# A change to a kernel

A Trainium2 kernel in Tile. Each change is traced through the code before it is run; then its result is given, and at the end why.

## The inputs

From the reference program:

~~~python
D_MODEL = 1024
BATCH = 1
SEQ = 256
DEPTH = 2
HEAD_DIM = 64
ATTN_SCALE = HEAD_DIM ** -0.5
SWA_HEADS = D_MODEL // 128
SWA_KV_HEADS = SWA_HEADS // 4
SWA_GROUP = SWA_HEADS // SWA_KV_HEADS
SWA_WINDOW = 128
SWA_BLOCK = 128
SC_WIDTH = D_MODEL // 2
SC_KSIZE = 3
MOBA_HEADS = D_MODEL // 128
MOBA_BLOCK = 256
MOBA_TOPK = 3
MOBA_QCHUNK = 32
N_ALIBI_HEADS = SWA_HEADS + MOBA_HEADS
FFN_HIDDEN = -(-8 * D_MODEL // (3 * 256)) * 256
ALPHA = (2 * DEPTH) ** 0.25
BETA = (8 * DEPTH) ** -0.25
LN_EPS = 1e-5
A_Q = SWA_HEADS * HEAD_DIM
A_KV = SWA_KV_HEADS * HEAD_DIM
C_QKV = MOBA_HEADS * HEAD_DIM
PROJ_SIZES = (A_Q, A_KV, A_KV,
              SC_WIDTH, SC_WIDTH, SC_WIDTH,
              C_QKV, C_QKV, C_QKV,
              D_MODEL, D_MODEL, D_MODEL)
PROJ_SPLITS = tuple(int(s) for s in np.cumsum(PROJ_SIZES)[:-1])
PROJ_WIDTH = int(sum(PROJ_SIZES))
kernel_name = 'hybrid_swa_shortconv_moba_deepnorm'
_drawn_inputs = setup_inputs
def setup_inputs(seed: int = 0) -> dict:
    key = jax.random.key(seed)
    ks = jax.random.split(key, 16)
    f32 = jnp.float32
    nrm = lambda k, shape, s: jax.random.normal(k, shape, f32) * s
    L = DEPTH
    br_in = SWA_HEADS * HEAD_DIM
    return {
        'x': jax.random.normal(ks[0], (BATCH, SEQ, D_MODEL), f32),
        'w_in': nrm(ks[1], (L, D_MODEL, PROJ_WIDTH), D_MODEL ** -0.5),
        'attn_sinks': nrm(ks[2], (L, SWA_HEADS), 0.5),
        'conv_w': nrm(ks[3], (L, SC_KSIZE, SC_WIDTH), SC_KSIZE ** -0.5),
        'w_branch_a': nrm(ks[4], (L, br_in, D_MODEL), br_in ** -0.5 * BETA),
        'w_branch_b': nrm(ks[5], (L, SC_WIDTH, D_MODEL), SC_WIDTH ** -0.5 * BETA),
        'w_branch_c': nrm(ks[6], (L, MOBA_HEADS * HEAD_DIM, D_MODEL), (MOBA_HEADS * HEAD_DIM) ** -0.5 * BETA),
        'w_out': nrm(ks[7], (L, D_MODEL, D_MODEL), D_MODEL ** -0.5 * BETA),
        'ln1_g': 1.0 + nrm(ks[8], (L, D_MODEL), 0.02),
        'ln1_b': nrm(ks[9], (L, D_MODEL), 0.02),
        'w_ffn_gate': nrm(ks[10], (L, D_MODEL, FFN_HIDDEN), D_MODEL ** -0.5 * BETA),
        'w_ffn_up': nrm(ks[11], (L, D_MODEL, FFN_HIDDEN), D_MODEL ** -0.5 * BETA),
        'w_ffn_down': nrm(ks[12], (L, FFN_HIDDEN, D_MODEL), FFN_HIDDEN ** -0.5 * BETA),
        'ln2_g': 1.0 + nrm(ks[13], (L, D_MODEL), 0.02),
        'ln2_b': nrm(ks[14], (L, D_MODEL), 0.02),
    }
def setup_inputs(seed=0):
    import zlib
    import numpy as np
    out = dict(_drawn_inputs(seed))
    spreads = {}
    factors = {'attn_sinks': 8.0}
    for name, (base, spread) in spreads.items():
        noise = np.random.default_rng([zlib.crc32(name.encode()), seed]).standard_normal(out[name].shape)
        drawn = base * np.exp(spread * noise) if base else spread * noise
        out[name] = jnp.asarray(drawn.astype(out[name].dtype))
    for name, factor in factors.items():
        out[name] = (out[name] * factor).astype(out[name].dtype)
    return out
~~~

## The kernel

This version passes the check below.

~~~python
from contextlib import ExitStack
import numpy as np
import concourse.bass as bass
import concourse.tile as tile
from concourse import mybir
from concourse._compat import with_exitstack
FT = mybir.dt.float32
FR = mybir.dt.float32r
AF = mybir.ActivationFunctionType
OP = mybir.AluOpType
AX = mybir.AxisListType
ENG = mybir.EngineType
P = 128
D = 1024
S = 256
L = 2
KD = D // P
FF = 2816
NF = FF // P
HD = 64
PIECE = 2048
CHUNK = 1024
RING = 4
RAWS = 3
N_IN, N_BR, N_OUT, N_FF, N_DN = 27, 6, 4, NF, NF // 2
PER_LAYER = N_IN + N_BR + N_OUT + N_FF + N_DN
F_A = 12
ALPHA = (2 * L) ** 0.25
LN_EPS = 1e-5
FAR = 1.0e30
def slope(i):
    return float(np.float32(2.0 ** (-8.0 * (i + 1.0) / 16)))
class Task:
    def __init__(self, ops, ready, due, then):
        self.ops, self.ready, self.due, self.then = list(ops), ready, due, then
    @property
    def done(self):
        return not self.ops
class Plan:
    HOP = 0.06
    def __init__(self):
        self.pe = 0.0
        self.free = {"A": 0.0, "V": 0.0, "G": 0.0}
        self.tasks = []
    def add(self, ops, ready=None, due=4.0, then=None):
        ready = self.pe if ready is None else ready
        t = Task(ops, ready + self.HOP, ready + due, then)
        self.tasks.append(t)
        return t
    def step(self, until):
        best = None
        for t in self.tasks:
            start = max(t.ready, self.free[t.ops[0][0]])
            if best is None or (start, t.due) < best[0]:
                best = (start, t.due), t
        if best is None or best[0][0] > until:
            return False
        start, t = best[0][0], best[1]
        engine, cost, emit = t.ops.pop(0)
        emit()
        self.free[engine] = start + cost
        t.ready = start + cost + self.HOP
        if t.done:
            self.tasks.remove(t)
            if t.then:
                t.then(t)
        return True
    def run(self):
        while self.step(self.pe):
            pass
    def finish(self, *tasks):
        for t in tasks:
            while not t.done:
                assert self.step(1e9)
            self.pe = max(self.pe, t.ready)
def pe_time(cols):
    return cols / 2400 + 0.0025
def dve(n):
    return "V", 0.07 + n * 0.00104
def fast(n):
    return "V", 0.07 + n * 0.00052
def act(n, extra=0.0):
    return "A", 0.07 + n * 0.00083 + extra
@with_exitstack
def trunk(ctx: ExitStack, tc: tile.TileContext, x, xt, w, sinks, conv, ln, out):
    nc = tc.nc
    pool = lambda name, bufs, **k: ctx.enter_context(tc.tile_pool(name=name, bufs=bufs, **k))
    const = pool("const", 1)
    raws = pool("raws", RAWS)
    wts = pool("wts", RING)
    keep = pool("keep", 1)
    work = pool("work", 2)
    ps = pool("ps", 4, space=bass.MemoryType.PSUM)
    ctx.enter_context(tc.manual_schedule(engines={ENG.PE, ENG.DVE, ENG.Activation}))
    T = Plan()
    place = {}
    for l in range(L):
        place[l * PER_LAYER + N_IN + N_BR + N_OUT - 1] = "A"
        place[l * PER_LAYER + N_IN + N_BR + N_OUT] = "B"
        place[l * PER_LAYER + PER_LAYER - 1] = "B"
    total = L * PER_LAYER
    slots = [0.0] * RING
    spare, ready, chunks, raw, landed, rawfree = {}, {}, {}, {}, {}, {}
    pos = {"load": 0, "split": 0, "take": 0}
    def load(cuts=1):
        j = pos["load"]
        if j >= total:
            return
        pos["load"] += 1
        raw[j] = raws.tile([P, PIECE], FT, name="raw")
        n = PIECE // cuts
        for c in range(cuts):
            nc.sync.dma_start(raw[j][:, c * n:(c + 1) * n], w[j][:, c * n:(c + 1) * n])
        landed[j] = max(landed.get(j - 1, 2.5), rawfree.get(j - RAWS, 0.0) + 2.0) + 3.0
        open_splits()
    def open_splits():
        while pos["split"] < pos["load"]:
            j = pos["split"]
            if j in place:
                if place[j] not in spare:
                    return
                t = spare.pop(place[j])
                both = keep.tile([P, 2, PIECE], FR, tag=place[j], name="w" + place[j])
                ready[j] = both[:, 0, :], both[:, 1, :]
            else:
                if not slots:
                    return
                t = slots.pop(0)
                ready[j] = wts.tile([P, PIECE], FR, name="wh"), wts.tile([P, PIECE], FR, name="wl")
            pos["split"] += 1
            split_piece(j, max(t, landed[j]))
    def split_piece(j, t, n=CHUNK):
        wh, wl = ready[j]
        def parts(s):
            return [act(n) + (lambda: nc.scalar.activation(wh[:, s], raw[j][:, s], AF.Copy),),
                    dve(n) + (lambda: nc.vector.tensor_sub(wl[:, s], raw[j][:, s], wh[:, s].bitcast(FT)),)]
        def last(task):
            rawfree[j] = task.ready
            load()
        need = T.pe + 5.2 * (j - pos["take"])
        ss = [slice(c, c + n) for c in range(0, PIECE, n)]
        chunks[j] = [T.add(parts(s), t, max(need - t, 0.0) + 0.001 * i, last if s.stop == PIECE else None)
                     for i, s in enumerate(ss)]
    def take():
        j = pos["take"]
        pos["take"] += 1
        T.run()
        T.finish(*chunks.pop(j))
        return j
    def drop(j):
        if j in place:
            spare[place[j]] = T.pe
        else:
            slots.append(T.pe)
        del ready[j]
        open_splits()
    waiting, rounds = [], []
    busy = [0]
    def later(task, fn):
        waiting.append((task, fn))
    def settled(task):
        return task is None or task.done and task.ready <= T.pe
    def tick(force=False):
        while True:
            T.run()
            go = [e for e in waiting if force or settled(e[0])]
            if go:
                waiting.remove(go[0])
                if go[0][0] is not None:
                    T.finish(go[0][0])
                go[0][1]()
            elif rounds and not busy[0] and (force or settled(rounds[0][0]())):
                busy[0] += 1
                when, fn = rounds.pop(0)
                if when() is not None:
                    T.finish(when())
                fn()
                if not force:
                    return
            else:
                return
    banks = {"mm": [], "o": []}
    def bank(shape, tag, name):
        t = ps.tile(shape, FT, tag=tag, name=name)
        if len(banks[tag]) >= 4:
            for task in banks[tag].pop(0):
                T.finish(task)
        banks[tag].append([])
        return t, banks[tag][-1]
    def mm(acc, a, b, start, stop, passes=1):
        nc.tensor.matmul(acc, a, b, start=start, stop=stop)
        T.pe += pe_time(passes * int(np.prod(b.shape[1:])))
    ident = const.tile([P, P], FT)
    nc.gpsimd.memset(ident, 0.0)
    nc.gpsimd.affine_select(out=ident, in_=ident, compare_op=OP.not_equal, fill=1.0, base=0,
                            pattern=[[-1, P]], channel_multiplier=1)
    half = const.tile([P, 1], FT)
    nc.gpsimd.memset(half, -0.5)
    warm = const.tile([P, 1], FT)
    nc.scalar.activation(warm, half, AF.Copy)
    def turn(src, n):
        tp, users = bank([P, n, P], "o", "tp")
        for i in range(n):
            nc.tensor.transpose(tp[:, i, :], src(i), ident)
            T.pe += pe_time(2 * P)
        return tp, users
    def halve(dst, src, n):
        return [act(n) + (lambda: nc.scalar.activation(dst[0], src, AF.Copy),),
                dve(n) + (lambda: nc.vector.tensor_sub(dst[1], src, dst[0].bitcast(FT)),)]
    def copy(dst, src, n):
        return [act(n) + (lambda: nc.scalar.activation(dst, src, AF.Copy),)]
    def mul(dst, a, b, n):
        return [dve(n) + (lambda: nc.vector.tensor_mul(dst, a, b),)]
    def after(users, *args, **k):
        users.append(T.add(*args, **k))
        return users[-1]
    xx = keep.tile([P, KD, 2, S], FR, name="xx")
    xk = [xx[:, k] for k in range(KD)]
    xs = keep.tile([P, KD, S], FT, tag="z", name="xs")
    for c in range(4):
        nc.scalar.dma_start(xs[:, 2 * c:2 * c + 2, :], xt[:, 2 * c:2 * c + 2, :])
    first = []
    for c in range(4):
        k2 = slice(2 * c, 2 * c + 2)
        first.append(T.add(halve((xx[:, k2, 0, :], xx[:, k2, 1, :]), xs[:, k2, :], 512), 3.0 + c, 0.0))
    load(cuts=4)
    load(cuts=2)
    load()
    xtok = keep.tile([P, 2, D], FT, name="xtok")
    for h in range(2):
        nc.scalar.dma_start(xtok[:, h, :], x[h * P:(h + 1) * P, :])
    cw = const.tile([P, L, 12], FT)
    nc.scalar.dma_start(cw, conv)
    sk = const.tile([P, L, 8], FT)
    nc.scalar.dma_start(sk, sinks.partition_broadcast(P))
    sk8 = const.tile([P, L, 8], FT)
    nc.gpsimd.tensor_scalar_mul(sk8, sk, 8.0)
    far_c = const.tile([P, 3, P], FT)
    far_w = const.tile([P, 3, P], FT)
    nc.gpsimd.iota(far_c[:, 0, :], pattern=[[-1, P]], base=0, channel_multiplier=1,
                   allow_small_or_imprecise_dtypes=True)
    nc.gpsimd.iota(far_c[:, 1:3, :], pattern=[[-1, 2 * P]], base=P, channel_multiplier=1,
                   allow_small_or_imprecise_dtypes=True)
    for i in (0, 2):
        nc.gpsimd.affine_select(out=far_c[:, i, :], in_=far_c[:, i, :], compare_op=OP.is_ge, fill=FAR,
                                base=0, pattern=[[-1, P]], channel_multiplier=1)
    nc.gpsimd.tensor_copy(far_w, far_c)
    nc.gpsimd.affine_select(out=far_w[:, 1, :], in_=far_w[:, 1, :], compare_op=OP.is_gt, fill=FAR,
                            base=0, pattern=[[1, P]], channel_multiplier=-1)
    def duo(j):
        return [t.rearrange("p (m k c) -> p m k c", m=2, k=KD) for t in ready[j]]
    def tokens(acc, wv, k, h, src, first, last):
        wh, wl = wv
        t = slice(h * P, (h + 1) * P)
        mm(acc, src[k][:, 0, t], wh, first, False)
        mm(acc, src[k][:, 0, t], wl, False, False)
        mm(acc, src[k][:, 1, t], wh, False, last)
    def gather(dst, acc):
        low = work.tile([P, S], FT, name="low", bufs=3)
        return copy(low, acc[:, 1, :], S) + [
            dve(S) + (lambda: nc.vector.tensor_add(dst, acc[:, 0, :], low),)]
    def whole(done):
        j = take()
        wh, wl = duo(j)
        for m in range(2):
            acc, users = bank([P, 2, S], "mm", "acc")
            for k in range(KD):
                mm(acc, wh[:, m, k, :], xk[k], k == 0, False)
                mm(acc[:, 1, :], wl[:, m, k, :], xk[k][:, 0, :], False, k == KD - 1)
            if m:
                drop(j)
            done(m, acc, users)
            tick()
    def half_pair(js, h, last):
        acc, users = bank([P, 2, 2, P], "mm", "hp")
        for n in range(2):
            if len(js) == n:
                js.append(take())
            wv = duo(js[n])
            for k in range(KD):
                tokens(acc[:, n, :, :], [t[:, :, k, :] for t in wv], k, h, xk, k == 0, k == KD - 1)
            if last:
                drop(js[n])
            T.run()
        return acc, users
    def attend(q, kt, qp, v, vsel, far, slopes, sink, dst, when):
        los = [slice(a * HD, (a + 1) * HD) for a in range(2)]
        pr, pts, tasks = [], [], []
        def soft(a, st, t, s):
            def top():
                nc.vector.tensor_reduce(st[:, 0:1], t[:, 0, :], axis=AX.X, op=OP.max)
                nc.vector.tensor_reduce(st[:, 1:2], t[:, 1:3, :], axis=AX.XY, op=OP.max)
                if sink is not None:
                    nc.vector.tensor_scalar(st[:, 2:4], st[:, 0:2], sink[1][a], -0.125, op0=OP.max, op1=OP.mult)
                else:
                    nc.vector.tensor_scalar_mul(st[:, 2:4], st[:, 0:2], -0.125)
            def power():
                nc.scalar.activation(t[:, 0, :], t[:, 0, :], AF.Exp, bias=st[:, 2:3], scale=0.125,
                                     accum_out=st[:, 4:5])
                nc.scalar.activation(t[:, 1:3, :], t[:, 1:3, :], AF.Exp, bias=st[:, 3:4], scale=0.125,
                                     accum_out=st[:, 5:6])
                if sink is not None:
                    nc.scalar.activation(st[:, 6:8], st[:, 2:4], AF.Exp, bias=sink[0][a], scale=1.0)
            def scale():
                if sink is not None:
                    nc.vector.tensor_add(st[:, 4:6], st[:, 4:6], st[:, 6:8])
                nc.vector.reciprocal(st[:, 6:8], st[:, 4:6])
                nc.vector.tensor_scalar_mul(t[:, 0, :], t[:, 0, :], st[:, 6:7])
                nc.vector.tensor_scalar_mul(t[:, 1:3, :], t[:, 1:3, :], st[:, 7:8])
            return [
                dve(384) + (lambda: nc.vector.scalar_tensor_tensor(t, far, -8.0 * slopes[a], s,
                                                                   op0=OP.mult, op1=OP.add),),
                dve(520) + (top,), act(384, 0.6) + (power,), dve(520) + (scale,)]
        def scores():
            ss = [bank([P, 3, P], "o", "s") for a in range(2)]
            for a in range(2):
                mm(ss[a][0][:, 1:3, :], q[los[a], qp, P:S], kt[a][los[a], 0:S], True, True, 4)
            for a in range(2):
                mm(ss[a][0][:, 0, :], q[los[a], qp, 0:P], kt[a][los[a], 0:P], True, True, 4)
            for a in range(2):
                st = work.tile([P, 8], FT, name="st", bufs=4)
                pr.append(work.tile([P, 3, P], FT, tag="prob", name="prob", bufs=4))
                tasks.append(after(ss[a][1], soft(a, st, pr[a], ss[a][0])))
            later(tasks[-1], turned)
        def turned():
            T.finish(*tasks)
            for a in range(2):
                tp, users = turn(lambda i: pr[a][:, i, :], 3)
                pts.append(work.tile([P, 3, P], FT, name="pt"))
                tasks.append(after(users, copy(pts[a], tp, 384)))
            later(tasks[-1], mixed)
        def mixed():
            T.finish(*tasks)
            yp, users = bank([P, S], "o", "yp")
            for a in range(2):
                nc.tensor.matmul(yp[los[a], :], v[:, 0, vsel[a]], pts[a][:, 0:2, :], start=True, stop=False)
            for a in range(2):
                nc.tensor.matmul(yp[los[a], P:S], v[:, 1, vsel[a]], pts[a][:, 2, :], start=False, stop=True)
            T.pe += pe_time(4 * 384)
            at["y"].append(after(users, halve(dst, yp, S), due=8.0))
            busy[0] -= 1
        rounds.append((when, scores))
    def norm(acc, h, g, b):
        r = xtok[:, h, :]
        stats = work.tile([P, 2, 6], FT, name="stats")
        mv = work.tile([P, 4], FT, name="mv")
        cs = [slice(c * 512, c * 512 + 512) for c in range(2)]
        def add(c):
            rc, (ac, users) = r[:, cs[c]], acc[h][c]
            return after(users, [
                dve(512) + (lambda: nc.vector.scalar_tensor_tensor(rc, rc, ALPHA, ac, op0=OP.mult, op1=OP.add),),
                dve(512) + (lambda: nc.vector.bn_stats(stats[:, c, :], rc),)], due=0.0)
        def spread():
            nc.vector.bn_aggr(mv[:, 0:2], stats)
            nc.vector.tensor_scalar_add(mv[:, 2:3], mv[:, 1:2], LN_EPS)
        def apply(c):
            rc = r[:, cs[c]]
            return [
                dve(512) + (lambda: nc.vector.scalar_tensor_tensor(rc, rc, mv[:, 0:1], g[:, cs[c]],
                                                                   op0=OP.subtract, op1=OP.mult),),
                dve(512) + (lambda: nc.vector.scalar_tensor_tensor(rc, rc, mv[:, 3:4], b[:, cs[c]],
                                                                   op0=OP.mult, op1=OP.add),)]
        def rest():
            one, two = apply(0), apply(1)
            return [dve(100) + (spread,),
                    ("G", 0.55, lambda: nc.gpsimd.tensor_tensor(mv[:, 3:4], mv[:, 2:3], half, op=OP.pow))], one, two
        return add, rest
    def renew(h, c):
        r = xtok[:, h, :]
        t = slice(h * P, (h + 1) * P)
        tp, users = turn(lambda i: r[:, (c * 4 + i) * P:(c * 4 + i + 1) * P], 4)
        k4 = slice(c * 4, c * 4 + 4)
        after(users, halve((xx[:, k4, 0, t], xx[:, k4, 1, t]), tp, 512), due=0.0)
        fresh.append(users[-1])
    fresh = []
    def project(src, pieces, held, l, i, last, jobs):
        gb = keep.tile([P, 2, D], FT, tag="z", name="gb")
        g, b = gb[:, 0, :], gb[:, 1, :]
        nc.gpsimd.dma_start(g, ln[l, i].partition_broadcast(P))
        nc.gpsimd.dma_start(b, ln[l, i + 1].partition_broadcast(P))
        acc = [[bank([P, 512], "o", "pr") for c in range(2)] for h in range(2)]
        kn = 2 * pieces
        def do(j, n, h, c):
            for i in range(2):
                wv = [t[:, i * D + c * 512:i * D + (c + 1) * 512] for t in ready[j]]
                tokens(acc[h][c][0], wv, 2 * n + i, h, src, n + i == 0, 2 * n + i == kn - 1)
        first = pieces - held
        for n in range(first):
            j = take()
            for h in range(2):
                for c in range(2):
                    do(j, n, h, c)
                    if h + c == 2:
                        drop(j)
                    tick()
        js = []
        for h in range(2):
            add, rest = norm(acc, h, g, b)
            order = [(n, c) for n in range(held - 2) for c in range(2)]
            order += [(n, c) for c in range(2) for n in range(held - 2, held)]
            for n, c in order:
                if n == len(js):
                    js.append(take())
                do(js[n], first + n, h, c)
                if h and c:
                    drop(js[n])
                if n == held - 1:
                    task = add(c)
                tick()
            def settle(h, rest):
                head, one, two = rest()
                ends = []
                def then(_):
                    ready_at = _.ready
                    for c, ops in enumerate((one, two)):
                        if last:
                            s = slice(c * 512, c * 512 + 512)
                            fn = lambda s=s: nc.sync.dma_start(out[h * P:(h + 1) * P, s], xtok[:, h, s])
                            T.add(ops, ready_at, 0.1 * c, lambda _, fn=fn: fn())
                        else:
                            later(T.add(ops, ready_at, 0.1 * c), lambda c=c: renew(h, c))
                return T.add(head, task.ready, 0.0, then)
            T.finish_later = None
            pending = task
            def chain(_, h=h, rest=rest):
                settle(h, rest)
            if pending.done:
                chain(pending)
            else:
                pending.then = chain
        if last:
            while T.tasks:
                T.step(1e9)
            return
        def refreshed(n):
            while len(fresh) < n:
                if waiting:
                    tick(True)
                else:
                    assert T.step(1e9)
            T.finish(*fresh[n - 2:n])
        fresh_base = 0
        refreshed(2)
        for job in jobs:
            job(0)
            tick()
        refreshed(4)
        fresh.clear()
        for job in jobs:
            job(1)
            tick()
    def mixer_tiles():
        mix = keep.tile([P, 18 * S + 4 * (S + 2)], FT, tag="mix", name="mix")
        aq, ak, av, cq, ck, cv = [
            mix[:, lo * S:hi * S].rearrange("p (k s) -> p k s", k=k)
            for lo, hi, k in ((0, 4, 4), (4, 5, 1), (5, 6, 2), (6, 10, 4), (10, 14, 4), (14, 18, 2))]
        return aq, ak[:, 0, :], av, cq, ck, cv, mix[:, 18 * S:].rearrange("p (k s) -> p k s", k=4)
    def qkv_pair(tiles, n):
        aq, ak, av, cq, ck, cv, up = tiles
        js = []
        def job(h):
            t = slice(h * P, h * P + P)
            acc, users = half_pair(js, h, h == 1)
            g = work.tile([P, 2, 2, P], FT, tag="prob", name="qh", bufs=4)
            flat = g.rearrange("p a b c -> p (a b) c")
            def back():
                if n == 0:
                    tp, users = turn(lambda i: flat[:, i, :], 4)
                    at["q0"].append(after(users, copy(aq[:, :, t], tp, 512)))
                    return
                tp, users = turn(lambda i: flat[:, (0, 2, 3)[i], :], 3)
                at["q1"].append(after(users, copy(av[:, h, :], flat[:, 1, :], P) + copy(ak[:, t], tp[:, 0, :], P)
                                      + copy(cq[:, 0:2, t], tp[:, 1:3, :], S)))
            later(after(users, copy(g, acc, 512)), back)
        return job
    at = {"q0": [], "q1": [], "y": []}
    mix = None
    for l in range(L):
        aq, ak, av, cq, ck, cv, up = tiles = mix or mixer_tiles()
        y = keep.tile([P, 3, 4, 2, S], FR, tag="A", name="y")
        nc.gpsimd.memset(up[:, :, 0:2], 0.0)
        def heads(dst, j, mark):
            def done(m, acc, users):
                at[mark] = after(users, gather(dst[:, 2 * j + m, :], acc))
            whole(done)
        def swa(j):
            attend(aq, (ak, ak), j, av, (slice(0, HD), slice(HD, P)), far_w, (slope(j), slope(j + 4)),
                   ([sk[:, l, i:i + 1] for i in (j, j + 4)], [sk8[:, l, i:i + 1] for i in (j, j + 4)]),
                   (y[:, 0, j, 0, :], y[:, 0, j, 1, :]), lambda: at["aq"])
        def moba(j):
            attend(cq, (ck[:, j, :], ck[:, j, :]), j, cv,
                   [slice((2 * j + a) * HD, (2 * j + a + 1) * HD) for a in range(2)],
                   far_c, (slope(8 + 2 * j), slope(9 + 2 * j)), None,
                   (y[:, 2, j, 0, :], y[:, 2, j, 1, :]), lambda: at["cv"])
        if l == 0:
            T.finish(*first)
            heads(aq, 0, "aq")
            heads(aq, 1, "aq")
            job = qkv_pair(tiles, 1)
            for h in range(2):
                job(h)
                tick()
        heads(cq, 1, "cq")
        tick(True)
        if l:
            at["aq"] = at["q0"][-1]
        T.finish(*at["q0"], *at["q1"])
        at["q0"], at["q1"], at["y"] = [], [], []
        for j in range(4):
            swa(j)
        heads(ck, 0, "ck")
        heads(ck, 1, "ck")
        accs = [bank([P, 512], "mm", "cv") for h in range(2)]
        for n in range(2):
            j = take()
            wv = [t.rearrange("p (k c) -> p k c", k=4) for t in ready[j]]
            for h in range(2):
                acc, users = accs[h]
                for k in range(4):
                    tokens(acc, [t[:, k, :] for t in wv], 4 * n + k, h, xk, n + k == 0, n == 1 and k == 3)
                if h:
                    drop(j)
                if n:
                    at["cv"] = after(users, copy(cv[:, h, :], acc, 512))
                tick()
        for j in range(4):
            moba(j)
        for j in range(2):
            hh = [work.tile([P, S], FT, tag="hh", name="hh") for m in range(2)]
            def conv_h(m, acc, users):
                after(users, gather(hh[m], acc))
            def conv_c(m, acc, users):
                t = work.tile([P, S], FT, name="t1")
                after(users, gather(t, acc) + mul(up[:, 2 * j + m, 2:], t, hh[m], S))
            def conv_b(m, acc, users):
                i = 2 * j + m
                t = work.tile([P, S], FT, name="t1")
                z = work.tile([P, S], FT, name="t2")
                def taps():
                    nc.vector.tensor_scalar_mul(z, up[:, i, 0:S], cw[:, l, i:i + 1])
                    nc.vector.scalar_tensor_tensor(z, up[:, i, 1:S + 1], cw[:, l, 4 + i:5 + i], z,
                                                   op0=OP.mult, op1=OP.add)
                    nc.vector.scalar_tensor_tensor(z, up[:, i, 2:S + 2], cw[:, l, 8 + i:9 + i], z,
                                                   op0=OP.mult, op1=OP.add)
                at["y"].append(after(users, gather(t, acc) + [dve(3 * S) + (taps,)] + mul(z, z, t, S)
                                     + halve((y[:, 1, i, 0, :], y[:, 1, i, 1, :]), z, S)))
            for part in (conv_h, conv_c, conv_b):
                whole(part)
        z = keep.tile([P, KD, S], FT, tag="z", name="z")
        gs = keep.tile([P, 2, KD, S], FT, tag="B", name="gs")
        sums = []
        def gates(b):
            for n in range(4):
                def done(m, acc, users):
                    g = gs[:, b % 2, 2 * n + m, :]
                    after(users, gather(g, acc), due=6.0)
                whole(done)
        def branch(b):
            gt = gs[:, b % 2]
            while rounds or busy[0]:
                tick(True)
            T.finish(*at["y"])
            for i in range(0, KD, 2):
                g2 = gt[:, i:i + 2, :]
                T.add([act(2 * S) + (lambda g2=g2: nc.scalar.activation(g2, g2, AF.Sigmoid),)], due=0.1 * i)
            for n in range(2):
                j = take()
                wh, wl = [t.rearrange("p (m k c) -> p m k c", m=4, k=4) for t in ready[j]]
                for m in range(4):
                    i = 4 * n + m
                    acc, users = bank([P, S], "mm", "br")
                    for k in range(4):
                        yk = y[:, b, k]
                        mm(acc, wh[:, m, k, :], yk[:, 0, :], k == 0, False)
                        mm(acc, wh[:, m, k, :], yk[:, 1, :], False, False)
                        mm(acc, wl[:, m, k, :], yk[:, 0, :], False, k == 3)
                    if m == 3:
                        drop(j)
                    zi, gi = z[:, i, :], gt[:, i, :]
                    if b == 0:
                        after(users, mul(zi, acc, gi, S))
                    else:
                        t = work.tile([P, S], FT, name="t1")
                        ops = mul(t, acc, gi, S)
                        ops += [dve(S) + (lambda zi=zi, t=t: nc.vector.tensor_add(zi, zi, t),)]
                        if b == 2:
                            ops += halve((mx[:, i, 0, :], mx[:, i, 1, :]), zi, S)
                        sums.append(after(users, ops, due=2.0))
                    tick()
        gates(0)
        gates(1)
        branch(0)
        branch(1)
        T.finish(*sums)
        mx = keep.tile([P, KD, 2, S], FR, tag="mix", name="mx")
        gates(2)
        branch(2)
        spare["A"] = spare["B"] = T.pe
        open_splits()
        T.finish(*sums)
        hid, last_f = [], []
        def ffn_pair(n):
            js = []
            def job(h):
                acc, users = half_pair(js, h, h == 1)
                g = work.tile([P, 2, P], FT, tag="prob", name="gh", bufs=4)
                gate, lift = acc[:, :, 0, :], acc[:, :, 1, :]
                ops = [act(S) + (lambda: nc.scalar.activation(g, gate, AF.Sigmoid),)]
                ops += mul(g, g, gate, S) + mul(g, g, lift, S)
                def back():
                    if not hid:
                        hid.append(keep.tile([P, F_A, 2, S], FR, tag="A", name="hidA"))
                    t = slice(h * P, h * P + P)
                    tp, users = turn(lambda i: g[:, i, :], 2)
                    after(users, halve((hid[0][:, n:n + 2, 0, t], hid[0][:, n:n + 2, 1, t]), tp, S))
                later(after(users, ops), back)
            return job
        project([mx[:, k] for k in range(KD)], N_OUT, N_OUT, l, 0, False, [ffn_pair(0), ffn_pair(2)])
        while waiting:
            tick(True)
        hid.append(keep.tile([P, NF - F_A, 2, S], FR, tag="mix", name="hidB"))
        hk = [hid[0][:, f] for f in range(F_A)] + [hid[1][:, f] for f in range(NF - F_A)]
        for f in range(4, NF):
            gu = [work.tile([P, S], FT, tag=t, name=t) for t in ("t1", "t2")]
            half_done = []
            def done(m, acc, users):
                half_done.append(users)
                ops = gather(gu[m], acc)
                if m:
                    T.finish()
                    g, u = gu
                    sg = work.tile([P, S], FT, tag="hh", name="sg")
                    ops += [act(S) + (lambda: nc.scalar.activation(sg, g, AF.Sigmoid),)]
                    ops += mul(g, g, sg, S) + mul(g, g, u, S) + halve((hk[f][:, 0, :], hk[f][:, 1, :]), g, S)
                last_f.append(after(users, ops))
            whole(done)
        T.finish(*last_f)
        last = l == L - 1
        mix = None if last else mixer_tiles()
        project(hk, N_DN, 3, l, 2, last, [] if last else [qkv_pair(mix, 0), qkv_pair(mix, 1)])
def pack(w_in, w_br, w_out, w_g, w_u, w_d):
    a = []
    def cols(m, lo, n=128):
        return m[:, lo:lo + n].reshape(-1, P, n).transpose(1, 0, 2)
    def put(*blocks):
        a.append(np.concatenate([b.reshape(P, -1) for b in blocks], axis=1))
    def two(lo):
        put(cols(w_in, lo), cols(w_in, lo + P))
    pair = lambda j: np.concatenate([cols(w_in, j * HD, HD), cols(w_in, (j + 4) * HD, HD)], axis=2)
    put(pair(0), pair(1))
    put(pair(2), pair(3))
    two(512)
    for lo in (2304, 2560, 2816, 3072):
        two(lo)
    cv = cols(w_in, 3328, 512)
    put(cv[:, :4])
    put(cv[:, 4:])
    for j in range(2):
        for lo in (768, 1792, 1280):
            two(lo + 256 * j)
    br = list(w_br)
    sel = np.concatenate([np.r_[j * HD:(j + 1) * HD, (j + 4) * HD:(j + 5) * HD] for j in range(4)])
    br[0] = br[0][sel]
    def gate(b):
        for n in range(4):
            two(3840 + 1024 * b + 256 * n)
    def branch(b):
        for n in range(2):
            put(*[cols(br[b], 512 * n + P * m) for m in range(4)])
    gate(0)
    gate(1)
    branch(0)
    branch(1)
    gate(2)
    branch(2)
    for n in range(N_OUT):
        put(cols(w_out, 0, D)[:, 2 * n:2 * n + 2])
    for f in range(NF):
        put(cols(w_g, f * P), cols(w_u, f * P))
    for n in range(N_DN):
        put(cols(w_d, 0, D)[:, 2 * n:2 * n + 2])
    assert len(a) == PER_LAYER
    return np.stack(a)
def kernel(x, w_in, attn_sinks, conv_w, w_branch_a, w_branch_b, w_branch_c, w_out,
           ln1_g, ln1_b, w_ffn_gate, w_ffn_up, w_ffn_down, ln2_g, ln2_b):
    import concourse.bacc as bacc
    from concourse.bass_utils import run_bass_kernel_spmd
    A = np.asarray
    x2 = A(x).reshape(S, D)
    arrays = {
        "x": np.ascontiguousarray(x2),
        "xt": np.ascontiguousarray(x2.T.reshape(KD, P, S).transpose(1, 0, 2)),
        "w": np.concatenate([pack(A(w_in)[l], [A(b)[l] for b in (w_branch_a, w_branch_b, w_branch_c)], A(w_out)[l],
                                  A(w_ffn_gate)[l], A(w_ffn_up)[l], A(w_ffn_down)[l]) for l in range(L)]),
        "sinks": np.ascontiguousarray(A(attn_sinks)),
        "conv": np.ascontiguousarray(A(conv_w).reshape(L, 3, 4, P).transpose(3, 0, 1, 2).reshape(P, L, 12)),
        "ln": np.ascontiguousarray(np.stack([A(v) for v in (ln1_g, ln1_b, ln2_g, ln2_b)], axis=1)),
    }
    nc = bacc.Bacc("TRN2", target_bir_lowering=False, num_devices=1)
    ap = {n: nc.dram_tensor(n, a.shape, FT, kind="ExternalInput").ap() for n, a in arrays.items()}
    out = nc.dram_tensor("out", (S, D), FT, kind="ExternalOutput").ap()
    with tile.TileContext(nc) as tc:
        trunk(tc, ap["x"], ap["xt"], ap["w"], ap["sinks"], ap["conv"], ap["ln"], out)
    r = run_bass_kernel_spmd(nc, [arrays], core_ids=[0])
    return r.results[0]["out"].reshape(1, S, D)
~~~

## The check

Each version is built for the chip and then run in the instruction-level simulator with its race detector on. The run must end, and the outputs must be finite and agree with the reference within bounds. A version can fail by a data race, a semaphore race, a deadlock, NaN or inf, wrong values, a read of memory that it has not written, or a refusal by the build. The simulator fills memory that was never written with NaN and refuses most reads of bytes that still belong to an earlier tile. Tile gives a tile its slot at its first write; tiles of one tag take their slots in the order in which the code first writes them, while other ready work may be reordered; a deadlock over slots is found when the kernel is built. The race detector takes semaphore waits and drains, with what follows from them, as order. Queue order serves between TensorE's matmuls and transposes, except in the row-tile case below; on another engine it does not order a compute instruction's write after an earlier compute instruction's read, whatever the distance. It also counts as data races, when nothing orders them, two engines on one PSUM bank and 32-partition quadrant, reads included; two matmuls from different row tiles of one tiling mode into one bank and quadrant; and two Pool instructions in which different Q7 cores both read or both write the same 16 partitions, the cores being counted from each operand's start partition. A wait on an engine's compute instruction covers its earlier compute instructions. Most reads of SBUF or PSUM bytes last written under another tensor's name are refused, padding included.

## Change 1, to the kernel above

~~~diff
--- before.py
+++ after.py
@@ -31,8 +31,8 @@
 def slope(i):
     return float(np.float32(2.0 ** (-8.0 * (i + 1.0) / 16)))
 class Task:
-    def __init__(self, ops, ready, due, then):
-        self.ops, self.ready, self.due, self.then = list(ops), ready, due, then
+    def __init__(self, ops, ready, due, then, needs):
+        self.ops, self.ready, self.due, self.then, self.needs = list(ops), ready, due, then, list(needs)
     @property
     def done(self):
         return not self.ops
@@ -42,14 +42,19 @@
         self.pe = 0.0
         self.free = {"A": 0.0, "V": 0.0, "G": 0.0}
         self.tasks = []
-    def add(self, ops, ready=None, due=4.0, then=None):
+    def add(self, ops, ready=None, due=4.0, then=None, needs=()):
         ready = self.pe if ready is None else ready
-        t = Task(ops, ready + self.HOP, ready + due, then)
+        t = Task(ops, ready + self.HOP, ready + due, then, needs)
         self.tasks.append(t)
         return t
     def step(self, until):
         best = None
         for t in self.tasks:
+            if t.needs:
+                if not all(n.done for n in t.needs):
+                    continue
+                t.ready = max([t.ready] + [n.ready for n in t.needs])
+                t.needs = []
             start = max(t.ready, self.free[t.ops[0][0]])
             if best is None or (start, t.due) < best[0]:
                 best = (start, t.due), t
@@ -169,11 +174,10 @@
                 if go[0][0] is not None:
                     T.finish(go[0][0])
                 go[0][1]()
-            elif rounds and not busy[0] and (force or settled(rounds[0][0]())):
+            elif rounds and not busy[0] and (force or all(settled(t) for t in rounds[0][0]())):
                 busy[0] += 1
                 when, fn = rounds.pop(0)
-                if when() is not None:
-                    T.finish(when())
+                T.finish(*when())
                 fn()
                 if not force:
                     return
@@ -466,50 +470,50 @@
             def back():
                 if n == 0:
                     tp, users = turn(lambda i: flat[:, i, :], 4)
-                    at["q0"].append(after(users, copy(aq[:, :, t], tp, 512)))
+                    at["q"].append(after(users, copy(aq[:, :, t], tp, 512)))
                     return
                 tp, users = turn(lambda i: flat[:, (0, 2, 3)[i], :], 3)
-                at["q1"].append(after(users, copy(av[:, h, :], flat[:, 1, :], P) + copy(ak[:, t], tp[:, 0, :], P)
+                at["q"].append(after(users, copy(av[:, h, :], flat[:, 1, :], P) + copy(ak[:, t], tp[:, 0, :], P)
                                       + copy(cq[:, 0:2, t], tp[:, 1:3, :], S)))
             later(after(users, copy(g, acc, 512)), back)
         return job
-    at = {"q0": [], "q1": [], "y": []}
+    at = {"q": [], "kv": [], "y": []}
     mix = None
     for l in range(L):
         aq, ak, av, cq, ck, cv, up = tiles = mix or mixer_tiles()
         y = keep.tile([P, 3, 4, 2, S], FR, tag="A", name="y")
         nc.gpsimd.memset(up[:, :, 0:2], 0.0)
+        at["kv"] = []
         def heads(dst, j, mark):
             def done(m, acc, users):
-                at[mark] = after(users, gather(dst[:, 2 * j + m, :], acc))
+                at[mark].append(after(users, gather(dst[:, 2 * j + m, :], acc)))
             whole(done)
         def swa(j):
             attend(aq, (ak, ak), j, av, (slice(0, HD), slice(HD, P)), far_w, (slope(j), slope(j + 4)),
                    ([sk[:, l, i:i + 1] for i in (j, j + 4)], [sk8[:, l, i:i + 1] for i in (j, j + 4)]),
-                   (y[:, 0, j, 0, :], y[:, 0, j, 1, :]), lambda: at["aq"])
+                   (y[:, 0, j, 0, :], y[:, 0, j, 1, :]), lambda: at["q"])
         def moba(j):
             attend(cq, (ck[:, j, :], ck[:, j, :]), j, cv,
                    [slice((2 * j + a) * HD, (2 * j + a + 1) * HD) for a in range(2)],
                    far_c, (slope(8 + 2 * j), slope(9 + 2 * j)), None,
-                   (y[:, 2, j, 0, :], y[:, 2, j, 1, :]), lambda: at["cv"])
+                   (y[:, 2, j, 0, :], y[:, 2, j, 1, :]), lambda: at["kv"])
         if l == 0:
             T.finish(*first)
-            heads(aq, 0, "aq")
-            heads(aq, 1, "aq")
+            heads(aq, 0, "q")
+            heads(aq, 1, "q")
             job = qkv_pair(tiles, 1)
             for h in range(2):
                 job(h)
                 tick()
-        heads(cq, 1, "cq")
-        tick(True)
-        if l:
-            at["aq"] = at["q0"][-1]
-        T.finish(*at["q0"], *at["q1"])
-        at["q0"], at["q1"], at["y"] = [], [], []
+        heads(cq, 1, "kv")
+        while waiting:
+            tick(True)
+        T.finish(*at["q"])
+        at["y"] = []
         for j in range(4):
             swa(j)
-        heads(ck, 0, "ck")
-        heads(ck, 1, "ck")
+        heads(ck, 0, "kv")
+        heads(ck, 1, "kv")
         accs = [bank([P, 512], "mm", "cv") for h in range(2)]
         for n in range(2):
             j = take()
@@ -521,17 +525,19 @@
                 if h:
                     drop(j)
                 if n:
-                    at["cv"] = after(users, copy(cv[:, h, :], acc, 512))
+                    at["kv"].append(after(users, copy(cv[:, h, :], acc, 512)))
                 tick()
         for j in range(4):
             moba(j)
         for j in range(2):
             hh = [work.tile([P, S], FT, tag="hh", name="hh") for m in range(2)]
+            made = {}
             def conv_h(m, acc, users):
-                after(users, gather(hh[m], acc))
+                made[m] = after(users, gather(hh[m], acc))
             def conv_c(m, acc, users):
                 t = work.tile([P, S], FT, name="t1")
-                after(users, gather(t, acc) + mul(up[:, 2 * j + m, 2:], t, hh[m], S))
+                made[2 + m] = after(users, gather(t, acc) + mul(up[:, 2 * j + m, 2:], t, hh[m], S),
+                                    needs=[made[m]])
             def conv_b(m, acc, users):
                 i = 2 * j + m
                 t = work.tile([P, S], FT, name="t1")
@@ -543,17 +549,18 @@
                     nc.vector.scalar_tensor_tensor(z, up[:, i, 2:S + 2], cw[:, l, 8 + i:9 + i], z,
                                                    op0=OP.mult, op1=OP.add)
                 at["y"].append(after(users, gather(t, acc) + [dve(3 * S) + (taps,)] + mul(z, z, t, S)
-                                     + halve((y[:, 1, i, 0, :], y[:, 1, i, 1, :]), z, S)))
+                                     + halve((y[:, 1, i, 0, :], y[:, 1, i, 1, :]), z, S),
+                                     needs=[made[2 + m]]))
             for part in (conv_h, conv_c, conv_b):
                 whole(part)
         z = keep.tile([P, KD, S], FT, tag="z", name="z")
         gs = keep.tile([P, 2, KD, S], FT, tag="B", name="gs")
-        sums = []
+        sums, raw_gates, sig = {}, {}, {}
         def gates(b):
             for n in range(4):
                 def done(m, acc, users):
                     g = gs[:, b % 2, 2 * n + m, :]
-                    after(users, gather(g, acc), due=6.0)
+                    raw_gates[b % 2, 2 * n + m] = after(users, gather(g, acc), due=6.0)
                 whole(done)
         def branch(b):
             gt = gs[:, b % 2]
@@ -562,7 +569,9 @@
             T.finish(*at["y"])
             for i in range(0, KD, 2):
                 g2 = gt[:, i:i + 2, :]
-                T.add([act(2 * S) + (lambda g2=g2: nc.scalar.activation(g2, g2, AF.Sigmoid),)], due=0.1 * i)
+                sig[i] = sig[i + 1] = T.add(
+                    [act(2 * S) + (lambda g2=g2: nc.scalar.activation(g2, g2, AF.Sigmoid),)], due=0.1 * i,
+                    needs=[raw_gates[b % 2, i], raw_gates[b % 2, i + 1]])
             for n in range(2):
                 j = take()
                 wh, wl = [t.rearrange("p (m k c) -> p m k c", m=4, k=4) for t in ready[j]]
@@ -578,26 +587,26 @@
                         drop(j)
                     zi, gi = z[:, i, :], gt[:, i, :]
                     if b == 0:
-                        after(users, mul(zi, acc, gi, S))
+                        sums[i] = after(users, mul(zi, acc, gi, S), needs=[sig[i]])
                     else:
                         t = work.tile([P, S], FT, name="t1")
                         ops = mul(t, acc, gi, S)
                         ops += [dve(S) + (lambda zi=zi, t=t: nc.vector.tensor_add(zi, zi, t),)]
                         if b == 2:
                             ops += halve((mx[:, i, 0, :], mx[:, i, 1, :]), zi, S)
-                        sums.append(after(users, ops, due=2.0))
+                        sums[i] = after(users, ops, due=2.0, needs=[sig[i], sums[i]])
                     tick()
         gates(0)
         gates(1)
         branch(0)
         branch(1)
-        T.finish(*sums)
+        T.finish(*sums.values())
         mx = keep.tile([P, KD, 2, S], FR, tag="mix", name="mx")
         gates(2)
         branch(2)
         spare["A"] = spare["B"] = T.pe
         open_splits()
-        T.finish(*sums)
+        T.finish(*sums.values())
         hid, last_f = [], []
         def ffn_pair(n):
             js = []
@@ -612,7 +621,7 @@
                         hid.append(keep.tile([P, F_A, 2, S], FR, tag="A", name="hidA"))
                     t = slice(h * P, h * P + P)
                     tp, users = turn(lambda i: g[:, i, :], 2)
-                    after(users, halve((hid[0][:, n:n + 2, 0, t], hid[0][:, n:n + 2, 1, t]), tp, S))
+                    last_f.append(after(users, halve((hid[0][:, n:n + 2, 0, t], hid[0][:, n:n + 2, 1, t]), tp, S)))
                 later(after(users, ops), back)
             return job
         project([mx[:, k] for k in range(KD)], N_OUT, N_OUT, l, 0, False, [ffn_pair(0), ffn_pair(2)])
@@ -622,17 +631,14 @@
         hk = [hid[0][:, f] for f in range(F_A)] + [hid[1][:, f] for f in range(NF - F_A)]
         for f in range(4, NF):
             gu = [work.tile([P, S], FT, tag=t, name=t) for t in ("t1", "t2")]
-            half_done = []
             def done(m, acc, users):
-                half_done.append(users)
                 ops = gather(gu[m], acc)
                 if m:
-                    T.finish()
                     g, u = gu
                     sg = work.tile([P, S], FT, tag="hh", name="sg")
                     ops += [act(S) + (lambda: nc.scalar.activation(sg, g, AF.Sigmoid),)]
                     ops += mul(g, g, sg, S) + mul(g, g, u, S) + halve((hk[f][:, 0, :], hk[f][:, 1, :]), g, S)
-                last_f.append(after(users, ops))
+                last_f.append(after(users, ops, needs=last_f[-1:] if m else ()))
             whole(done)
         T.finish(*last_f)
         last = l == L - 1
~~~

### Trace

1. Diff inventory.
 - `Task`/`Plan.add`: a `needs` list, default `()`.
 - `Plan.step`: skips a task until its `needs` are done, then raises `ready`.
 - `tick`: the round condition becomes a list of tasks.
 - `qkv_pair`, `heads`, `swa`, `moba`: marks merge into `at["q"]` and `at["kv"]`; the forced drain becomes `while waiting`.
 - `conv_*`: `made` links tiles `hh`, `up`, `t1`, `t2`.
 - `gates`/`branch`: `raw_gates`, `sig`, and `sums` as a dict, over `gs`, `z`, `mx`.
 - `ffn_pair`: appends to `last_f`. FFN loop: `needs=last_f[-1:]`, and the empty `T.finish()` goes.
 No new tile, tag, shape or instruction appears; only emission order and planned times change.

2. Constructor and callers. `Task` gains a required argument, but the only constructor call is in `add`, which passes it. Positional calls such as `T.add(head, task.ready, 0.0, then)` and `T.add(parts(s), t, ..., last ...)` still map to ops, ready, due, then. `after` forwards `**k`, so `needs=` arrives.

3. Can `finish` trip `assert self.step(1e9)` because every task is blocked? Each `needs` names a task already built when the new one is added: `made[m]`, `raw_gates[...]`, `sig[i]`, the old `sums[i]`, `last_f[-1:]`. In `sums[i] = after(..., needs=[sig[i], sums[i]])` the right side is evaluated first, so it holds the previous branch's task. The graph is acyclic, and the oldest blocked task always has an emittable ancestor in `self.tasks`. The assertion holds.

4. `at["q"]` is never cleared. In layer 0 it gets 4 tasks from `heads(aq,...)` and 2 from `qkv_pair(tiles, 1)`; 4 more come from `project`'s jobs. `T.finish` on done tasks only evaluates `max(self.pe, t.ready)` with past times. Could a round in layer 1 start before the `back` copies exist? `while waiting: tick(True)` runs first, and with `force` each entry of `waiting` is taken and its function called, so every `q` copy is added. `T.finish(*at["q"])` then emits them, before `swa(j)` appends rounds. Layer 1's `aq`, `ak`, `av`, `cq[:, 0:2]` are all covered.

5. Does `moba` see all its inputs? `at["kv"] = []` stands at each layer's head. Then 2 tasks come from `heads(cq, 1, "kv")`, 4 from `ck`, 2 from `cv`. The rounds are appended after all 8, and the lambda looks up `at["kv"]` when called. A layer-0 lambda reading layer 1's list is excluded: `while rounds or busy[0]: tick(True)` in `branch(0)` empties the rounds within the layer. `cq[:, 2:4]` and `ck`, earlier not named in the condition, are now awaited.

6. `at["y"] = []` after the drain: the previous layer's entries were finished in `branch`, and no new round has run. New entries come only from `mixed` and `conv_b`.

7. Conv, j=0: "mm" bank calls in order h0, h1, c0, c1, b0, b1; each call finishes the users of the bank four earlier. `made` is new per j. c0 needs h0, so `hh[0]` is written before `mul(up..., t, hh[0])` is emitted. b0 needs c0, so `up[:, 0, 2:]` is written before `taps`. Slots of `t1` (2): may the first write of b0's tile come before c0's reader? The need on c0 bars it. For j=1, call h0 finishes c0 of j=0 and thus frees `hh[0]`; call c0 finishes b0, call c1 finishes b1. No first write is emitted ahead of the last reader of its slot.

8. Gates. Keys `(b % 2, 2*n + m)` run over 0..7. `gates(2)` overwrites keys `(0, i)` only after `T.finish(*sums.values())`; those are branch-1 tasks, each needing its branch-0 task, so the last reader of `gs[:, 0]` is emitted earlier. In branch 2, `sig[6]` needs `raw_gates[0, 6]` and `[0, 7]`, the two most recent gathers, so the in-place Sigmoid cannot be emitted ahead of the add that writes it. The multiplication with `gi` needs `sig[i]`. Emission order now follows data order, and Tile's access tracking makes the semaphores from it.

9. Does holding the branch tasks give a slot deadlock on `t1` (bufs 2)? In branches 1 and 2 each task does `mul(t, acc, gi)` then `tensor_add(zi, zi, t)`, both on VectorE. Suppose tasks 0..3 are released together. mul0 goes first. add0 is ready 0.06 after the engine is free, so mul1 starts ahead of it. After mul1, add0 and mul2 tie at the engine's free time and `due` decides; `due` is fixed at `add` time from a growing `T.pe`, so add0 wins. Then add1 against mul2: add1 wins. At most two `t1` tiles are open; mul2 follows add0. The sigmoids are released in order 0, 2, 4, 6, which preserves this.

10. PSUM banks held longer by blocked tasks: `bank` calls `T.finish` on the users four back before the new matmuls are emitted, so a PE write always comes after its slot's readers in emission. `mx` shares tag `mix` with the attention tiles; the rounds and `at["y"]` were finished before it is created.

11. FFN. For m=0 `needs=()`. For m=1 `last_f[-1:]` must be the m=0 task of the same f. `tick()` lies between; could a `back` append there? `while waiting: tick(True)` before the loop empties `waiting`, and nothing in the loop calls `later`. So f=4 links correctly, as do f=12 and f=21. `t1` of f+2 is first written by the m=0 task of f+2, added about four half-pieces (each 8·768/2400 ≈ 2.6 µs) after the m=0 task of f. The m=1 chain of f takes about 2.6 µs and its need was due a half-piece earlier. Its release is not delayed in any ordinary trip, so the slot's reader remains ahead. `t2` of f+2 comes with bank call 2f+5, which finishes task 2f+1 outright.

12. `low` (bufs 3): blocked tasks hold back their copy too, since `needs` gates the first op. No extra `low` tile is opened while waiting.

13. `ffn_pair` appends in `back`, within the layer that built its `last_f`, and `T.finish(*last_f)` now also covers `hid[0][:, 0:4]` before `project` reads it. The removed `half_done` and `T.finish()` emitted nothing, so no wait goes with them.

14. Weighing. Every new condition orders a reader after its writer in emission, adds no cycle, and the slot rotations examined stay ordered. The riskiest point is a delayed reader against a rotated `t1` slot; `needs=[made[2 + m]]` and the bank's `T.finish` close it in the convolution, the `due` order in the branches. Shifted planned times leave a small remainder in the time-based FFN rotation. The forecast is a pass.

Verdict before the run: it passes the check (chance of passing: 93 in 100).

### Result

The version deadlocked.

~~~text
DeadlockException: Deadlock detected!
Tile gb_6454 (needed by I-6455, InstDMACopy from kernel.py::383) is waiting for a slot of tag 'z' of pool 'keep' (bufs=1); all of that tag's slots are held by z_5283.
Tile wA_6348 (needed by I-6351, InstActivation from kernel.py::140) is waiting for a slot of tag 'A' of pool 'keep' (bufs=1); all of that tag's slots are held by y_4475.
Tile raw_6436 (needed by I-6437, InstDMACopy from kernel.py::118) is waiting for a slot of tag 'raw' (without tag= or offset=, a tile's tag is its name) of pool 'raws' (bufs=3); all of that tag's slots are held by raw_6206, raw_6254, raw_6355.
Tile br_6416 (needed by I-6418, InstMatmult from kernel.py::195) is waiting for a slot of tag 'mm' of pool 'ps' (bufs=4); all of that tag's slots are held by br_6333, br_6358, br_6375, br_6397.
If the tiles on a line above must be live at the same time, raise bufs= for their tag or give some of them another tag.
  line 708, in kernel: with tile.TileContext(nc) as tc:
~~~

## Trying a fix

wA_6348 is written on ScalarE at I-6351 while y_4475 holds tag A. In layer 0, drop after the last w_out piece leaves spare["A"] set, so layer 1's drop of its first branch(2) piece, after br_6333, lets open_splits make wA. That write awaits y's last branch(2) matmuls. br_6416, the fourth later bank, awaits br_6333, whose chain is held up, likely behind that write in queue order. gb and raw only follow. The added needs hold the branch(2) sums tasks back and shift the order, likely letting the split go first. A repair can cancel tokens from before y and gs take their tags, "B" included. The token after branch(2) also precedes the last readers of gs, so it belongs after T.finish.

~~~diff
--- before.py
+++ after.py
@@ -482,4 +482,5 @@
     for l in range(L):
         aq, ak, av, cq, ck, cv, up = tiles = mix or mixer_tiles()
+        spare.clear()
         y = keep.tile([P, 3, 4, 2, S], FR, tag="A", name="y")
         nc.gpsimd.memset(up[:, :, 0:2], 0.0)
@@ -605,7 +606,7 @@
         gates(2)
         branch(2)
+        T.finish(*sums.values())
         spare["A"] = spare["B"] = T.pe
         open_splits()
-        T.finish(*sums.values())
         hid, last_f = [], []
         def ffn_pair(n):
~~~

In both layers wA and wB can now open only after every branch(2) matmul and every sums task is emitted, so no reader of y or gs stands behind their first writes. Pieces 33 to 35 of a layer still fit the ring, and take of piece 36 comes after open_splits. No space is added. The remaining risk is that shifted planned times expose another rotation, most likely t1 in the FFN loop; it is modest. Chance of passing: 82 in 100.

The patched version passed the check.

The run confirms that the build no longer deadlocks and that the version passes; it was not run on a chip. The patch cures the fault. Moving `T.finish(*sums.values())` ahead may add more order than this fault needed: it gives up emitting the A and B splits among branch 2's last `sums` tasks. Neither hunk ran alone, so the need for each is unproven. `drop` is another place to mend.

## Why change 1 failed

The rule comes from the message and from queue order: with one slot to a tag, the new tile's first write may not be emitted, on an in-order engine, ahead of work on which the old tile's last readers still depend. A mark in `spare` records one release, and it expires when another tile takes the tag.

Nothing in the kernel before the change enforced this. The same `drop` line stands there, and likely only the planned times kept the wA split behind the last reads of `y`; that was not run separately.

On a chip. The build stops while the instructions are being ordered, so no program exists and nothing reaches a chip.

The trace in hindsight. No step visited `drop`, `spare` or tag "A". Step 10 checked the reuse of tag `mix` by `mx` and stopped there, though the weight tile made with `tag=place[j]` shares tag "A" with `y`. Following `spare` from layer 0 into layer 1 would have shown the entry surviving.

Step 3's "The graph is acyclic" is true of `needs` alone; it says nothing of waits between in-order queues and slots. Step 10's "a PE write always comes after its slot's readers in emission" likewise does not make those readers run: a reader emitted behind a blocked instruction stays blocked.

Step 14 therefore weighed the wrong slot, and its "adds no cycle" holds only for `needs`. Steps 9 and 11 argued from planned times and `due`, and step 14 admitted a remainder for the FFN rotation. The patched version passed with those lines unchanged, so no `t1` fault showed in its schedule; that does not prove the timing arguments for another one. The counts in steps 4, 5 and 11 hold on recount.

To carry over. When a change moves the emission times of a hand-ordered schedule, follow every "slot is free" mark through to the next layer, and check that, while every slot of a tag is held, no new tile's first write is emitted in an in-order queue ahead of work on which the last readers of the tile whose slot it takes still depend.
